# A change to a kernel

A Trainium2 kernel in raw Bass for eight cores. Each change is traced through the code before it is run; then its result is given, and at the end why.

## The inputs

From the reference program:

~~~python
D_MODEL = 1024
BATCH = 16
SEQ = 2048
DEPTH = 2
EPS = 1e-6
POOL_WINDOWS = (2, 4, 8, 16)
POOL_GROUPS = 4
POOL_DH = D_MODEL // 8
POOL_WIDTH = POOL_GROUPS * POOL_DH
CONV_WIDTH = D_MODEL // 2
CONV_K = 3
AB_IN = POOL_WIDTH + 3 * CONV_WIDTH
AB_OUT = POOL_WIDTH + CONV_WIDTH
SGU_CHUNK = 128
SGU_GROUPS = 4
SGU_DH = D_MODEL // 8
SGU_WIDTH = SGU_GROUPS * SGU_DH
SB_HEADS = 8
SB_DH = 64
SB_WIDTH = SB_HEADS * SB_DH
SB_BLOCK = 128
CD_IN = 2 * SGU_WIDTH + 3 * SB_WIDTH
CD_OUT = SGU_WIDTH + SB_WIDTH
D_FF = 4 * D_MODEL
N_AB = (DEPTH + 1) // 2
N_CD = DEPTH // 2
kernel_name = 'hybrid_pool_conv_sgu_stickbreak_trunk'
def setup_inputs(seed: int = 0) -> dict:
    key = jax.random.key(seed)
    ks = jax.random.split(key, 20)
    nrm = jax.random.normal
    f32 = jnp.float32
    res_scale = 1.0 / math.sqrt(2 * DEPTH)
    return {
        'x': nrm(ks[0], (BATCH, SEQ, D_MODEL), f32),
        'mix_norm_g': 1.0 + 0.01 * nrm(ks[1], (DEPTH, D_MODEL), f32),
        'mlp_norm_g': 1.0 + 0.01 * nrm(ks[2], (DEPTH, D_MODEL), f32),
        'ab_w_in': nrm(ks[3], (N_AB, D_MODEL, AB_IN), f32) * D_MODEL ** -0.5,
        'pool_w': nrm(ks[4], (N_AB, POOL_GROUPS, POOL_DH, POOL_DH), f32) * POOL_DH ** -0.5,
        'pool_scale': 1.0 + 0.02 * nrm(ks[5], (N_AB, POOL_GROUPS, POOL_DH), f32),
        'conv_w': nrm(ks[6], (N_AB, CONV_K, CONV_WIDTH), f32) * CONV_K ** -0.5,
        'conv_b': 0.01 * nrm(ks[7], (N_AB, CONV_WIDTH), f32),
        'ab_w_out': nrm(ks[8], (N_AB, AB_OUT, D_MODEL), f32) * AB_OUT ** -0.5 * res_scale,
        'cd_w_in': nrm(ks[9], (N_CD, D_MODEL, CD_IN), f32) * D_MODEL ** -0.5,
        'sgu_norm_g': 1.0 + 0.01 * nrm(ks[10], (N_CD, SGU_WIDTH), f32),
        'sgu_norm_b': 0.01 * nrm(ks[11], (N_CD, SGU_WIDTH), f32),
        'sgu_w': nrm(ks[12], (N_CD, SGU_GROUPS, SGU_CHUNK, SGU_CHUNK), f32) * SGU_CHUNK ** -0.5,
        'sgu_b': 1.0 + 0.01 * nrm(ks[13], (N_CD, SGU_GROUPS, SGU_CHUNK), f32),
        'cd_w_out': nrm(ks[14], (N_CD, CD_OUT, D_MODEL), f32) * CD_OUT ** -0.5 * res_scale,
        'mlp_w1': nrm(ks[15], (DEPTH, D_MODEL, D_FF), f32) * D_MODEL ** -0.5,
        'mlp_w2': nrm(ks[16], (DEPTH, D_FF, D_MODEL), f32) * D_FF ** -0.5 * res_scale,
        'final_norm_g': 1.0 + 0.01 * nrm(ks[17], (D_MODEL,), f32),
    }
~~~

## The kernel

This version passes the check below. Parts that the changes do not touch are left out, as marked.

~~~python
import contextlib
import collections
import numpy as np
import concourse.bass as bass
import concourse.mybir as mybir
from concourse.bass_utils import run_bass_kernel_spmd
F32 = mybir.dt.float32
BF16 = mybir.dt.bfloat16
AF = mybir.ActivationFunctionType
ALU = mybir.AluOpType
NCORES = 8
SEQ = 2048
D = 1024
NSEQ = 2
UT = 1024
TT = 512
# ... lines 17 to 28 left out
STAGES = (("F", 0, 0), ("M", 0, 0), ("F", 0, 1), ("M", 0, 1), ("S", 0, 0), ("F", 1, 0), ("M", 1, 0),
          ("F", 1, 1), ("M", 1, 1), ("S", 0, 1), ("S", 1, 0), ("S", 1, 1))
LAST = len(STAGES) - 1
B_L0IN, B_L0OUT, B_MLP, B_U, B_VV, B_V, B_K, B_Q, B_L1OUT = 0, 16, (24, 116), 88, 92, 96, 100, 104, 108
NBLK = 180
SQ = ((slice(0, 2), slice(2, 4), 0), (slice(4, 6), slice(6, 8), 4),
# ... lines 35 to 105 left out
    return dict(wblk=wblk, cf=cf, cb=cb, sg=sg)
class Group:
    def __init__(self, gid, n, k, m, ph, t, i, q, tick, nt, hf):
        self.gid, self.n, self.k, self.m, self.ph = gid, n, k, m, ph
        self.kind, self.s, self.u = STAGES[n]
        self.t, self.i, self.q, self.tick, self.nt, self.hf = t, i, q, tick, nt, hf
# ... lines 112 to 118 left out
def groups():
    out = []
    tick = 0
# ... lines 122 to 125 left out
    for n, (kind, s, u) in enumerate(STAGES):
# ... lines 127 to 194 left out
        self.first, self.end = c == self.nch - 1, c == 0
        self.w = [(r + e + 1) * 128 if self.first else 512 for e in range(2)]
        self.tick = None
class Plan:
    def __init__(self):
        self.groups = groups()
# ... lines 201 to 205 left out
        self.end = self.groups[-1].tick + self.groups[-1].nt
# ... lines 207 to 217 left out
    def weights(self):
# ... lines 219 to 223 left out
        for g in self.groups:
            ws = []
            for b in blocks_of(g):
                key = (g.n, b)
# ... lines 228 to 248 left out
    def attention(self):
        S = self.start
# ... lines 251 to 314 left out
        for n, (kind, s, u) in enumerate(STAGES):
# ... lines 316 to 338 left out
        self.pre = {}
# ... lines 340 to 344 left out
        for key, tick in self.norm_at.items():
# ... lines 346 to 349 left out
    def banks(self):
        self.aux_bs = {("warm",): 0, ("x", 0, 0): 1}
        bs, tn = 2, 0
        for g in self.groups:
            for tick in range(g.tick, g.tick + g.nt):
                for a in self.aux_at.get(tick, ()):
# ... lines 356 to 361 left out
                g.tn = tn
                tn += 1
        for a in self.aux_at.get(self.end, ()):
            self.aux_bs[a] = bs
            bs += 1
    def spread(self):
# ... lines 368 to 373 stand in the diff
            for t in range(2):
                for c in range(8):
                    a = self.tick_m(n, 4 + c + 8 * t)
                    self.sq_at[a].append(("r2", n, c, t))
                    if c % 2:
                        self.sum_at[a + 1].append(("r2", n, c // 2, t))
                    if c % 4 == 3:
                        self.tree_at[a + 1].append(("r2", n, c // 4, t))
            for i, (c, t, hf) in enumerate(w2_order(n)):
                if hf is not None:
                    continue
                g = self.by[(n, i + 96 + (32 if kind == "F" else 0))]
                e = g.tick + g.nt - 1
                self.sq_at[e + 1].append(("nrm", n, c, t))
                if c % 2:
                    self.sum_at[e + 1].append(("nrm", n, c // 2, t))
                if kind == "F":
                    self.spill_at[e + 2].append((n, c, t))
            for t in range(2):
                a = self.norm_at.get(("nrm", n, t))
# ... lines 394 to 399 stand in the diff
                        self.out_at[b + 1].append((n, c, t))
        for c in range(8):
            self.sq_at[XSQ + c // 2].append(("x", 0, c, 1))
        for (n, t), b in self.pre.items():
            for c in range(8):
                self.xl_at[b + 3 * c].append((n, t, 0, c))
                self.sq_at[b + 3 * c + 4].append(("pre", n, c, t))
                if c % 2:
                    self.sum_at[b + 3 * c + 5].append(("pre", n, c // 2, t))
                if c % 4 == 3:
                    self.tree_at[b + 3 * c + 6].append(("pre", n, c // 4, t))
                self.xl_at[b + 36 + 3 * c].append((n, t, 1, c))
                self.mul_at[b + 43 + 3 * c].append(("pre", n, c, t))
        for n in (0, 2, 5, 7):
            for t in range(2):
                for c in range(8):
                    a = self.start[n + 2] - 4 + 2 * (t * 8 + c) if STAGES[n + 2][0] == "F" else self.start[n + 1] + HLOAD + t * 8 + c
# ... lines 417 to 469 left out
SCAN = -1
CARRY = 1
SUB = 1
TURN = 3
WARM = 48
FILL0 = 10
# ... lines 476 to 482 stand in the diff
        return self
    def put(self, *a, **k):
        return self
    matmul = activation = tensor_tensor = tensor_scalar = scalar_tensor_tensor = tensor_tensor_scan = put
    tensor_copy = memset = bn_stats = bn_aggr = dma_start = dma_start_transpose = put
class Lane:
    def __init__(self, marks, eng):
        self.marks, self.eng, self.passed = marks, eng, {}
        self.do = Quiet() if eng is None else eng
    def wait_ge(self, name, value):
        if self.eng is not None and self.passed.get(name, 0) < value:
            self.passed[name] = value
            self.eng.wait_ge(self.marks.sems[name], value)
class Marks:
    def __init__(self):
        self.at, self.count, self.sems = {}, {}, {}
    def inc(self, name, *keys, step=1):
        self.count[name] = self.count.get(name, 0) + step
        for key in keys:
            self.at[key] = (name, self.count[name])
        return self.sems.get(name), step
    def land(self, name, *keys):
        return self.inc(name, *keys, step=16)
    def due(self, *key):
        return self.at.get(key, ("", 0)) if not self.sems else self.at[key]
    def restart(self, sems):
        self.count, self.sems = {}, sems
class Trunk:
    def __init__(self):
        nc = self.nc = bass.Bass("TRN2", target_bir_lowering=False, dynamic_dma_scratch_size=4096)
        self.P = Plan()
        self.marks = Marks()
# ... lines 515 to 519 left out
        self.oT = nc.dram_tensor("oT", [NSEQ, D, SEQ], F32, kind="ExternalOutput").ap()
# ... lines 521 to 546 left out
        self.X2 = sb("X2", [128, 8, UT], BF16)
# ... lines 548 to 556 left out
        self.ms = sb("ms", [128, 4, TT], F32)
# ... lines 558 to 567 left out
        self.Pr = sb("P", [128, NP, 2, PW], F32)
# ... lines 569 to 601 left out
    def gcol(self, j):
        return self.cf[:, j:j + 1]
    @staticmethod
    def ts(t):
        return slice(t * TT, (t + 1) * TT)
# ... lines 607 to 609 left out
    def last_mm(self, n, t=1):
        P = self.P
        if STAGES[n][0] == "M":
            return ("mm", P.by[(n, 39 if t else 38)].gid)
        return ("mm", P.gid_m(n, 111) if t else P.gid_m(n, 107))
    def before_pair(self, n, p):
        P = self.P
# ... lines 617 to 620 left out
            return None
        m = next(m for m in range(n - 1, -1, -1) if STAGES[m] == ("F", g.s, 0))
        return next((m, q) for q in range(8) if (P.by[(m, 4 * q)].i, P.by[(m, 4 * q)].t) == (g.i, 1))
    def ff(self, j):
        return (self.mix, j) if j < 8 else (self.ffB, j - 8)
    def sq_rows(self, kind):
# ... lines 627 to 633 stand in the diff
        if n in (10, 11) and c < 5:
            r = 4 + 2 * (c - 3)
            return self.X2f[:, r:r + 2, t * 256:(t + 1) * 256]
        return self.h[:, c, self.ts(t)].rearrange("p (a n) -> p a n", a=2)
    def out_buf(self, n, c, t):
        if n + 1 < len(STAGES) and STAGES[n + 1][0] == "F":
            if c % 2:
                return self.stg[:, (4 * t + c // 2) % 3, :].rearrange("p (a n) -> p a n", a=2)
            return self.X2f[:, c:c + 2, t * 256:(t + 1) * 256]
        if c % 2 == 0:
            return self.mixf[:, c:c + 2, t * 256:(t + 1) * 256]
        return self.ffBf[:, c - 1:c + 1, t * 256:(t + 1) * 256]
    def half_buf(self, c, hf):
        F = self.mixf if c < 4 else self.ffBf
        return F[:, 2 * (c % 4):2 * (c % 4) + 2, 256 + hf * 128:384 + hf * 128]
    def tensor_program(self, pe):
        P, due, inc = self.P, self.marks.due, self.marks.inc
# ... lines 651 to 657 left out
        ins.then_inc(*inc("pe_small", ("small", ("x", 0, 0))))
# ... lines 659 to 673 left out
    def pe_main(self, pe, g, half):
        P, due, inc = self.P, self.marks.due, self.marks.inc
        ts = self.ts(g.t)
# ... lines 677 to 681 left out
        if g.ph in ("xb", "gc", "pa", "gb"):
# ... lines 683 to 686 left out
            else:
                pe.wait_ge(*due("x1", g.n, 7, g.t))
# ... lines 689 to 705 left out
        if g.ph == "w2" and g.hf is not None:
            ts = slice(TT + g.hf * 256, TT + g.hf * 256 + 256)
# ... lines 708 to 728 left out
        if half == g.nt - 1:
            ins.then_inc(*inc("pe_main", ("mm", g.gid)))
    def pe_small(self, pe, a):
        P, due, inc = self.P, self.marks.due, self.marks.inc
# ... lines 733 to 750 left out
        else:
            kind, n, t = a
            cols = self.ts(t) if kind != "half" else slice(TT + t * 256, TT + t * 256 + 256)
# ... lines 754 to 756 left out
            rows = (0, 2) if kind in ("r2", "pre") else (0, 4, 2, 1)
            for i, r in enumerate(rows):
                if kind in ("r2", "pre"):
                    pe.wait_ge(*due("tree", kind, n, i, t))
                elif kind == "half" and i < 2:
                    pe.wait_ge(*due("sum", "nrm", n, i, 1))
# ... lines 763 to 765 left out
        ins.then_inc(*inc("pe_small", ("small", a)))
    def pe_logits(self, pe, x):
        due, inc = self.marks.due, self.marks.inc
# ... lines 769 to 779 left out
    def pe_value(self, pe, x):
        due, inc = self.marks.due, self.marks.inc
# ... lines 782 to 790 left out
        for j in range(4):
            q0 = j * 128 if x.first else 0
            for h in range(2):
                ins = pe.do.matmul(av[h * 64:(h + 1) * 64, q0:512],
                                lhsT=self.V[:, x.c * 4 + j, x.a * 128 + h * 64:x.a * 128 + (h + 1) * 64],
                                rhs=self.Wk[:, G % NWK, j * 2 + h, q0:512], start=x.first and j == 0, stop=x.end and j == 3, skip_group_check=True)
        ins.then_inc(*inc("pe_value", ("value", G)))
    def ao_before(self, x):
# ... lines 799 to 804 stand in the diff
            self.act_square(act, ("x", 0, c, 0))
        self.act_norm(act, ("x", 0, 0))
        for g in P.groups:
            for tick in range(g.tick, g.tick + g.nt):
                if tick == g.tick + g.nt - 1:
                    self.act_main(act, g)
# ... lines 811 to 816 stand in the diff
        ps = self.bank(g.bs)
        prev = STAGES[g.n - 1][0] if g.n else ""
        if g.ph == "xb":
            if g.q >= 2:
                act.wait_ge(*due("conv_set", g.n, g.q - 2))
            elif g.n:
                act.wait_ge(*due("gated", g.n - 1, 7) if prev == "M" else due(*self.last_mm(g.n - 1)))
            act.wait_ge(*due("mm", g.gid))
            act.do.activation(out=self.CY[g.q % 2][:], in_=ps, func=AF.Copy).then_inc(
                *inc("act_free", ("free", g.bs), ("y0", g.n, g.q)))
        elif g.ph == "pa":
            p = g.q % 2
            act.wait_ge(*due("cc", g.n, g.q))
            act.do.activation(out=self.CY[p][:], in_=self.CC[p][:, 2:514], func=AF.Identity, scale=self.gcol(52 + g.i),
                           bias=self.gcol(56 + g.i)).then_inc(*inc("act_conv", ("y1", g.n, g.q)))
            if g.q >= 2:
                act.wait_ge(*due("small", ("map", g.n, g.q - 2)))
            act.wait_ge(*due("mm", g.gid))
            act.do.activation(out=self.PA[p][:, 16:528], in_=ps, func=AF.Copy).then_inc(
                *inc("act_free", ("free", g.bs), ("pa", g.n, g.q)))
        elif g.ph == "out":
            if prev == "M":
                act.wait_ge(*due(*self.last_mm(g.n - 1)))
            elif prev == "S":
                act.wait_ge(*due("small", ("nrm", g.n - 1, g.t)))
                if g.kind == "F":
                    for c in range(0, 8, 2):
                        act.wait_ge(*due("stored", g.n - 1, c, g.t))
            act.wait_ge(*due("free", g.bs))
            act.do.activation(out=self.X2[:, g.i, ts], in_=self.h[:, g.i, ts], func=AF.Copy,
                           scale=self.gcol((8 if g.kind == "F" else 24) + g.i)).then_inc(*inc("act_x", ("x2", g.n, g.i, g.t)))
        elif g.ph == "w1" and relu_engine(g) == "act":
# ... lines 849 to 851 left out
            act.wait_ge(*due("mm", g.gid))
            act.do.activation(out=self.tmp[:, b, :], in_=ps, func=AF.Relu).then_inc(*inc("act_free", ("free", g.bs)))
            if square_engine(g) == "act":
                F, r = self.ff(g.i)
                self.ff_room(act, g)
                act.wait_ge(*due("free", g.bs))
                act.do.activation(out=F[:, r, ts], in_=self.tmp[:, b, :], func=AF.Square).then_inc(
                    *inc("act_ff", ("ff", g.n, g.q, g.i, g.t), ("tmp", g.tn)))
        elif g.ph == "w2" and g.hf is not None:
            i, odd = g.i // 2, g.i % 2
            row = range(8)[SQ[i][odd]][g.hf]
            for k in range(2):
                act.wait_ge(*due("sum", "nrm", g.n, k, 1))
            if i == 3:
                act.wait_ge(*due("sum", "half", g.n, 2, g.hf))
            act.wait_ge(*due("h2", g.n, g.i, 2 + g.hf))
            act.do.activation(out=self.X2f[:, row, 256:512], in_=self.h[:, g.i, TT + g.hf * 256:TT + g.hf * 256 + 256],
                           func=AF.Square).then_inc(*inc("act_square", ("hsq", g.i, g.hf)))
        elif g.ph == "u":
            act.wait_ge(*due(*self.last_mm(g.n - 1)))
            act.wait_ge(*due("mm", g.gid))
            act.do.activation(out=self.mix[:, g.i, ts], in_=ps, func=AF.Gelu).then_inc(
                *inc("act_free", ("free", g.bs), ("u", g.n, g.i, g.t)))
        elif g.ph == "vv":
            if g.i >= NV:
                act.wait_ge(*due("gated", g.n, g.i - NV))
            act.wait_ge(*due(*self.last_mm(g.n - 1)))
            act.wait_ge(*due("mm", g.gid))
            act.do.activation(out=self.vt[g.i % NV][:], in_=ps, func=AF.Gelu).then_inc(
                *inc("act_free", ("free", g.bs), ("vt", g.n, g.i)))
        elif g.ph == "v":
# ... lines 883 to 886 left out
            act.wait_ge(*due("mm", g.gid))
            act.do.activation(out=self.V[:, g.u * 8 + g.i, :], in_=ps, func=AF.Copy).then_inc(
                *inc("act_free", ("free", g.bs), ("V", g.s, g.u * 8 + g.i)))
        elif g.ph == "k":
            if g.s == 1:
                act.wait_ge(*due("logits", max(x.v for x in P.visits if x.s == 0)))
            act.wait_ge(*due("mm", g.gid))
            act.do.activation(out=self.kT[:, g.i, self.gs(g.u, g.t)], in_=ps, func=AF.Copy).then_inc(
                *inc("act_free", ("free", g.bs), ("kT", g.s, g.i, g.u * 2 + g.t)))
        elif g.ph == "q":
            if g.n > 1:
                act.wait_ge(*due("logits", max(x.v for x in P.visits if (x.s, x.u) < (g.s, g.u))))
            act.wait_ge(*due("mm", g.gid))
            act.do.activation(out=self.qT[:, g.i, ts], in_=ps, func=AF.Copy).then_inc(
                *inc("act_free", ("free", g.bs), ("qT", g.s, g.u, g.i, g.t)))
    def ff_room(self, eng, g):
        due = self.marks.due
        if g.q == 1:
            eng.wait_ge(*due("mm", self.P.gid_m(g.n, 62 + g.t)))
        elif g.i >= 8:
            eng.wait_ge(*due("small", ("r2", g.n, g.t)))
        elif g.n in (10, 11):
            eng.wait_ge(*due("stored", g.n - 1, g.i - g.i % 2, g.t))
        else:
            eng.wait_ge(*due("mm", self.P.gid_m(g.n, 7 + 8 * g.t)))
    def act_square(self, act, key):
        due, inc = self.marks.due, self.marks.inc
        kind, n, c, t = key
        i, odd = c // 2, c % 2
        P = self.P
# ... lines 917 to 922 left out
        elif kind == "pre":
            src = self.stg[:, (t * 16 + c) % 3, :]
            act.wait_ge(*due("mm", P.by[(n, 31)].gid))
            act.wait_ge(*due("stg", n, t, 0, c))
        elif kind == "r2":
            if STAGES[n][0] == "F":
                act.wait_ge(*due("conv_set", n, 7))
                act.wait_ge(*due("small", ("map", n, 7)))
            elif STAGES[n - 1][0] == "M":
                act.wait_ge(*due("gated", n - 1, 7))
            else:
                for k in range(1, 8, 2):
                    act.wait_ge(*due("stored", n - 1, k, t))
            act.wait_ge(*due("free", P.groups[P.gid_m(n, c + 8 * t)].bs))
        else:
            act.wait_ge(*due("mm", P.gid_m(n, 95)))
            act.wait_ge(*due("h2", n, c, t))
        act.do.activation(out=Xf[:, SQ[i][odd], t * 256:(t + 1) * 256], in_=src.rearrange("p (a n) -> p a n", a=2),
                       func=AF.Square).then_inc(*inc("act_square", ("sq", kind, n, c, t)))
    def act_norm(self, act, key):
        due, inc = self.marks.due, self.marks.inc
        kind, n, t = key
# ... lines 945 to 951 stand in the diff
        elif kind in ("nrm", "pre", "half") and key in self.norm_prev:
            act.wait_ge(*due(*self.norm_prev[key]))
        act.wait_ge(*due("small", key))
        act.do.activation(out=m, in_=ps, func=AF.Ln, scale=1.0 / D, bias=self.gcol(60)).then_inc(
            *inc("act_free", ("free", P.aux_bs[key]), ("ln", key)))
        act.wait_ge(*due("ln", key))
        act.do.activation(out=m, in_=m, func=AF.Exp, scale=-1.0 if kind == "r2" else -0.5).then_inc(*inc("act_ms", ("ms", key)))
    def act_beside(self, act, tick):
        P, due, inc = self.P, self.marks.due, self.marks.inc
        for x, e in P.sig_at.get(tick, ()):
# ... lines 962 to 964 left out
        for a in P.aux_at.get(tick, ()):
            if a[0] == "map":
# ... lines 967 to 969 left out
                act.wait_ge(*due("small", a))
                act.do.activation(out=self.mix[:, pg, self.ts(g.t)], in_=self.bank(P.aux_bs[a]), func=AF.Copy,
                               scale=self.gcol(40 + pg)).then_inc(*inc("act_free", ("free", P.aux_bs[a]), ("pool", g.n, pg, g.t)))
# ... lines 973 to 988 left out
        for key in P.sq_at.get(tick, ()):
# ... lines 990 to 993 left out
    def mix_room(self, eng, g):
        due = self.marks.due
        if g.n == 0:
            return
        if STAGES[g.n - 1][0] == "M":
            eng.wait_ge(*due("c_out", g.n - 1, g.t))
        else:
            eng.wait_ge(*due(*self.last_mm(g.n - 1)))
    def vector_program(self, dve):
        P, due, inc = self.P, self.marks.due, self.marks.inc
# ... lines 1004 to 1015 left out
        for tick in range(P.end, P.end + 10):
            self.dve_beside(dve, tick)
    def first_norm(self, dve, c, t):
        due, inc = self.marks.due, self.marks.inc
        dve.wait_ge(*due("ms", ("x", 0, t)))
        dve.wait_ge(*due("small", ("x", 0, t)))
        dve.do.scalar_tensor_tensor(out=self.X1[:, c, self.ts(t)], in0=self.h[:, c, self.ts(t)], scalar=self.gcol(c),
                                 in1=self.ms_of("x", t), op0=ALU.mult, op1=ALU.mult).then_inc(*inc("dve_x", ("x", 0, c, t)))
    def square_sum(self, eng, name, key):
        due, inc = self.marks.due, self.marks.inc
        kind, n, i, t = key
        X, Xf = self.sq_rows(kind)
        hs = slice(t * 256, (t + 1) * 256)
        eng.wait_ge(*due("sq", kind, n, 2 * i, t))
        eng.wait_ge(*due("sq", kind, n, 2 * i + 1, t))
        eng.do.tensor_tensor(out=X[:, SQ[i][2], self.ts(t)].rearrange("p (a n) -> p a n", a=2), in0=Xf[:, SQ[i][0], hs],
                          in1=Xf[:, SQ[i][1], hs], op=ALU.add).then_inc(*inc(name, ("sum", kind, n, i, t)))
    def dve_main(self, dve, g):
        P, due, inc = self.P, self.marks.due, self.marks.inc
        ts = self.ts(g.t)
        ps = self.bank(g.bs)
        p = g.q % 2
        if g.ph == "gc":
# ... lines 1039 to 1043 left out
            dve.wait_ge(*due("mm", g.gid))
            dve.do.tensor_tensor(out=self.CC[p][:, 2:514], in0=ps, in1=self.CY[p][:], op=ALU.mult).then_inc(
                *inc("dve_free", ("free", g.bs), ("cc", g.n, g.q)))
        elif g.ph == "pa":
            for k in (1, 0):
                dve.wait_ge(*due("y1" if k else "y2", g.n, g.q))
                dve.do.scalar_tensor_tensor(out=self.CY[p][:], in0=self.CC[p][:, k:k + 512], scalar=self.gcol(44 + k * 4 + g.i),
                                         in1=self.CY[p][:], op0=ALU.mult, op1=ALU.add).then_inc(
                    *inc("dve_conv", ("y2" if k else "y3", g.n, g.q)))
        elif g.ph == "gb":
            self.mix_room(dve, g)
            dve.wait_ge(*due("y3", g.n, g.q))
            dve.wait_ge(*due("mm", g.gid))
            dve.do.tensor_tensor(out=self.mix[:, 4 + g.i, ts], in0=ps, in1=self.CY[p][:], op=ALU.mult).then_inc(
                *inc("dve_free", ("free", g.bs), ("conv", g.n, g.i, g.t), ("conv_set", g.n, g.q)))
        elif g.ph == "out":
            dve.wait_ge(*due("h_in", g.n, g.i, g.t))
            if g.n in (10, 11):
                dve.wait_ge(*due("result", g.n - 1, g.i, g.t))
            dve.wait_ge(*due("mm", g.gid))
# ... lines 1064 to 1066 left out
        elif g.ph == "w1" and relu_engine(g) == "dve":
            if g.tn >= NTMP:
                dve.wait_ge(*due("tmp", g.tn - NTMP))
            dve.wait_ge(*due("mm", g.gid))
            dve.do.tensor_scalar(out=self.tmp[:, g.tn % NTMP, :], in0=ps, scalar1=0.0, scalar2=None, op0=ALU.max).then_inc(
                *inc("dve_free", ("free", g.bs)))
        elif g.ph == "w2":
            cols = slice(0, TT) if g.hf is None else slice(g.hf * 256, g.hf * 256 + 256)
            m = self.tmp[:, g.tn % NTMP, 0:cols.stop - cols.start]
            dve.wait_ge(*due("tmp", g.tn - NTMP))
            dve.wait_ge(*due("ms", ("r2", g.n, g.t)))
            dve.wait_ge(*due("mm", g.gid))
            dve.do.tensor_tensor(out=m, in0=ps[:, 0:cols.stop - cols.start], in1=self.ms[:, g.t, cols], op=ALU.mult).then_inc(
                *inc("dve_free", ("free", g.bs)))
            if add_engine(g) == "dve":
                self.add_back(dve, "dve_h", g)
            if g.hf is not None and g.i % 2:
                i = g.i // 2
                rows = [range(8)[sl][g.hf] for sl in SQ[i][0:2]]
# ... lines 1086 to 1091 stand in the diff
                                  in1=self.X2f[:, rows[1], hs], op=ALU.add).then_inc(*inc("dve_sum", ("sum", "half", g.n, i, g.hf)))
    def add_back(self, eng, name, g):
        due, inc = self.marks.due, self.marks.inc
        cols = self.ts(g.t) if g.hf is None else slice(TT + g.hf * 256, TT + g.hf * 256 + 256)
        m = self.tmp[:, g.tn % NTMP, 0:cols.stop - cols.start]
        h = self.h[:, g.i, cols]
        if g.q == 1:
            eng.wait_ge(*due("h1", g.n, g.i, g.t))
        else:
            eng.wait_ge(*due("x2", g.n, g.i, g.t))
            eng.wait_ge(*due("sq", "r2", g.n, g.i, g.t))
# ... lines 1103 to 1108 stand in the diff
            if key[0] == "pre":
                kind, n, c, t = key
                dve.wait_ge(*due("stg", n, t, 1, c))
                dve.wait_ge(*due("ms", ("pre", n, t)))
                dve.wait_ge(*due("small", ("pre", n, t)))
                dve.do.scalar_tensor_tensor(out=self.X1[:, c, self.ts(t)], in0=self.stg[:, (t * 16 + 8 + c) % 3, :], scalar=self.gcol(c),
# ... lines 1115 to 1139 stand in the diff
            for c in range(8)[4 * tick - 24:4 * tick - 20]:
                self.first_norm(dve, c, 1)
        if tick in P.half_at:
            hf, c0, c1 = P.half_at[tick]
            for c in range(c0, c1):
                dve.wait_ge(*due("ms", ("half", LAST, hf)))
# ... lines 1146 to 1152 stand in the diff
            w = 2 ** (4 - g.i)
            p = g.q % 2
            dve.wait_ge(*due("window", g.n, g.q))
            dve.do.scalar_tensor_tensor(out=self.PB[p][:], in0=self.PS[p][:, 16:528], scalar=1.0 / w, in1=self.PA[p][:, 16:528],
                                     op0=ALU.mult, op1=ALU.subtract).then_inc(
                *inc("dve_diff", ("diff0", g.n, g.q), *([] if g.u == 0 and g.t == 0 else [("diff", g.n, g.q)])))
        for x, e, h in P.scan_at.get(tick, ()):
            self.dve_scan(dve, x, e, h)
    def dve_scan(self, dve, x, e, h):
        P, due, inc = self.P, self.marks.due, self.marks.inc
# ... lines 1163 to 1183 left out
        dve.do.tensor_tensor_scan(out=pr[:, h, 0:w][:, ::-1], data0=self.ps[e][:, h * 512:h * 512 + w][:, ::-1],
                               data1=low[:, ::-1], initial=init, op0=ALU.mult, op1=ALU.max).then_inc(
            *inc("dve_scan", ("scan", x.v, e, h)))
    def dve_gating(self, dve, tick):
        P, due, inc = self.P, self.marks.due, self.marks.inc
# ... lines 1189 to 1195 left out
        for a in P.aux_at.get(tick, ()):
            if a[0] == "bias":
                dve.wait_ge(*due("small", a))
                for k in range(4):
                    gs = slice(k * 128, (k + 1) * 128)
                    dve.do.scalar_tensor_tensor(out=self.sbias[:, gs], in0=self.bank(P.aux_bs[a])[:, gs], scalar=self.gcol(68 + k),
                                             in1=self.sgst[:, 1024 + k * 128:1152 + k * 128], op0=ALU.mult, op1=ALU.add).then_inc(
                        *inc("dve_free", ("free", P.aux_bs[a]), ("sbias",)))
            if a[0] == "sgu":
# ... lines 1205 to 1208 left out
                dve.wait_ge(*due("small", a))
                for k in range(4):
                    gs = slice(k * 128, (k + 1) * 128)
                    dve.do.scalar_tensor_tensor(out=self.vt[v][:, gs], in0=ps[:, gs], scalar=self.gcol(64 + k), in1=self.sbias[:, gs],
                                             op0=ALU.mult, op1=ALU.add).then_inc(
# ... lines 1214 to 1218 left out
                dve.do.tensor_tensor(out=self.mix[:, 0:4, ns], in0=self.vt[v][:].rearrange("p (g t) -> p g t", g=4),
                                  in1=self.mix[:, 0:4, ns], op=ALU.mult).then_inc(*inc("dve_gate", ("gated", n, i)))
        g = self.vv_of.get(tick - 2)
        if g is not None:
            v = g.i % NV
            dve.wait_ge(*due("rstd", g.n, g.i))
            dve.do.tensor_scalar(out=self.vn[v][:], in0=self.vt[v][:], scalar1=self.st6[:, v, 6:7], scalar2=self.st6[:, v, 7:8],
                              op0=ALU.subtract, op1=ALU.mult).then_inc(*inc("dve_vn", ("vn", g.n, g.i)))
        if tick == self.bias_tick - 2:
            dve.wait_ge(*due("sg"))
            dve.do.tensor_tensor(out=self.wmt[:], in0=self.sgst[:, 0:512], in1=self.sgst[:, 512:1024], op=ALU.mult).then_inc(
                *inc("dve_const", ("wmt",)))
    def gpsimd_program(self, pool):
        P, due, inc, land = self.P, self.marks.due, self.marks.inc, self.marks.land
        for x in P.loads[0:RING]:
# ... lines 1234 to 1239 left out
            if x["pos"] == 3:
                pool.do.dma_start(out=self.cb[:, 640:1280], in_=self.cb_d).then_inc(*land("dma_cb", ("cb",)))
# ... lines 1242 to 1247 left out
        for tick in range(P.end, P.end + 10):
            self.pool_beside(pool, tick)
    def load_fresh(self, pool, x):
        land = self.marks.land
        pool.do.dma_start(out=self.ring[:, x["slot"], :], in_=self.wblk[x["b"]]).then_inc(
            *land("dma_fresh%d" % x["slot"], ("ring", x["pos"])))
    def pool_main(self, pool, g):
        P, due, inc = self.P, self.marks.due, self.marks.inc
# ... lines 1256 to 1261 left out
        elif g.ph == "w1" and square_engine(g) == "pool":
            F, r = self.ff(g.i)
# ... lines 1264 to 1266 left out
            pool.do.tensor_tensor(out=F[:, r, self.ts(g.t)], in0=m, in1=m, op=ALU.mult).then_inc(
# ... lines 1268 to 1271 left out
        P, due = self.P, self.marks.due
# ... lines 1273 to 1278 left out
    def pool_edge(self, pool, g):
        due, inc = self.marks.due, self.marks.inc
# ... lines 1281 to 1285 left out
        elif g.n:
            pool.wait_ge(*due("gated", g.n - 1, 7) if STAGES[g.n - 1][0] == "M" else due(*self.last_mm(g.n - 1)))
# ... lines 1288 to 1292 left out
    def pool_window(self, pool, g):
        due, inc = self.marks.due, self.marks.inc
# ... lines 1295 to 1301 left out
        pool.do.tensor_copy(out=self.haloC[:, g.i, :], in_=self.CC[p][:, 512:514]).then_inc(*inc("pool_halo", ("halo_out", g.n, g.q)))
# ... lines 1303 to 1311 left out
        pool.do.tensor_copy(out=self.haloA[:, pg, :], in_=A[:, 512:528]).then_inc(*inc("pool_halo", ("edge_out", g.n, g.q)))
# ... lines 1313 to 1325 left out
        if seq0:
# ... lines 1327 to 1329 left out
            pool.do.tensor_tensor(out=tmp, in0=S1[:, 16:32], in1=self.cf[:, 80 + pg * 16:96 + pg * 16], op=ALU.mult).then_inc(
                *inc("pool_window", ("window", g.n, g.q)))
    def pool_beside(self, pool, tick):
        P, due, inc = self.P, self.marks.due, self.marks.inc
# ... lines 1334 to 1348 left out
        if g is not None:
            r = self.st6[:, g.i % NV, 7:8]
            pool.wait_ge(*due("var", g.n, g.i))
            pool.do.tensor_tensor(out=r, in0=r, in1=self.gcol(60), op=ALU.add).then_inc(*inc("pool_rstd", ("eps", g.n, g.i)))
            pool.wait_ge(*due("eps", g.n, g.i))
            pool.do.tensor_tensor(out=r, in0=r, in1=self.gcol(61), op=ALU.pow).then_inc(*inc("pool_rstd", ("rstd", g.n, g.i)))
# ... lines 1355 to 1361 left out
        for key in P.sum_at.get(tick, ()):
            self.square_sum(pool, "pool_sum", key)
        for kind, n, i, t in P.tree_at.get(tick, ()):
            X = self.sq_rows(kind)[0]
            ts = self.ts(t)
            a, b = ((0, 4), (2, 1))[i]
            pool.wait_ge(*due("sum", kind, n, 2 * i, t))
            pool.wait_ge(*due("sum", kind, n, 2 * i + 1, t))
            pool.do.tensor_tensor(out=X[:, a, ts], in0=X[:, a, ts], in1=X[:, b, ts], op=ALU.add).then_inc(
                *inc("pool_sum", ("tree", kind, n, i, t)))
    def sync_program(self, sp):
        P, due, land = self.P, self.marks.due, self.marks.land
        sp.do.dma_start(out=self.cf[:], in_=self.cf_d).then_inc(*land("dma_cf", ("cf",)))
        for t in range(2):
# ... lines 1376 to 1382 stand in the diff
            self.sp_weights(sp, g)
        for tick in range(P.end, P.end + 10):
            self.sp_beside(sp, tick)
        for key in self.results:
            sp.wait_ge(*due(*key))
    def load_h(self, sp, n, c, t):
        kind, s, u = STAGES[n]
        src = (self.xT if kind == "F" else self.hsp)[s, c * 128:(c + 1) * 128, self.gs(u, t)]
        sp.do.dma_start(out=self.staged(n, c, t), in_=src.rearrange("p (a n) -> p a n", a=2)).then_inc(
            *self.marks.land("dma_h%d_%d" % (c, t), ("h_in", n, c, t)))
    def sp_weights(self, sp, g):
        P, due, land = self.P, self.marks.due, self.marks.land
        for x in P.keep_at.get(g.gid, ()):
            sp.wait_ge(*due("ring", x["pos"]))
            sp.do.dma_start(out=self.wbf[x["b"]], in_=self.ring[:, x["slot"], :]).then_inc(
                *land("dma_keep%d" % x["slot"], ("kept", x["pos"])))
# ... lines 1399 to 1406 left out
    def sp_beside(self, sp, tick):
        P, due, land = self.P, self.marks.due, self.marks.land
# ... lines 1409 to 1422 left out
        for n, c, t in P.out_at.get(tick, ()):
            kind, s, u = STAGES[n]
            sp.wait_ge(*due("result", n, c, t))
            sp.do.dma_start(out=self.oT[s, c * 128:(c + 1) * 128, self.gs(u, t)].rearrange("p (a n) -> p a n", a=2),
                         in_=self.out_buf(n, c, t)).then_inc(*land("dma_out%d_%d" % (c, t), ("stored", n, c, t)))
        for n, c, t in P.hl_at.get(tick, ()):
            kind, s, u = STAGES[n]
            if STAGES[n - 1][0] == "M":
                sp.wait_ge(*due("xm", n - 1, c, t))
                sp.wait_ge(*due("spilled", n - 2, c, t))
            elif n in (10, 11) and c < 3:
# ... lines 1434 to 1437 left out
                else:
                    sp.wait_ge(*due("x1", 7, 7, 1))
            elif n in (10, 11) and c < 5:
                sp.wait_ge(*due("small", ("nrm", n - 1, t)))
            else:
                sp.wait_ge(*due("result", n - 1, c, t))
# ... lines 1444 to 1446 left out
        for n, c, t in P.spill_at.get(tick, ()):
            kind, s, u = STAGES[n]
            sp.wait_ge(*due("h2", n, c, t))
            sp.do.dma_start(out=self.hsp[s, c * 128:(c + 1) * 128, self.gs(u, t)], in_=self.h[:, c, self.ts(t)]).then_inc(
                *land("dma_spill%d_%d" % (c, t), ("spilled", n, c, t)))
        for n, t, way, c in P.xl_at.get(tick, ()):
            kind, s, u = STAGES[NEXT_F[n]]
            k = t * 16 + way * 8 + c
            if k >= 3:
                b = k - 3
                t0, w0, c0 = b // 16, b // 8 % 2, b % 8
                sp.wait_ge(*(due("x1", NEXT_F[n], c0, t0) if w0 else due("sq", "pre", n, c0, t0)))
            elif n:
                sp.wait_ge(*due("x1", n, 7, 1))
                if n == 5:
                    for e in range(1, 8, 2):
                        sp.wait_ge(*due("stored", 4, e, 1))
# ... lines 1464 to 1466 left out
        if m is not None:
# ... lines 1468 to 1471 left out
            sp.do.dma_start(out=self.csp[s, :, :, self.gs(u, t)].rearrange("g p n -> p g n"), in_=self.mix[:, 0:4, self.ts(t)]).then_inc(
                *land("dma_c%d" % t, ("c_out", n, t)))
        for n, t, a in P.ml_at.get(tick, ()):
            kind, s, u = STAGES[n]
            X = self.X1 if n in (10, 11) else self.mix
            if n in (4, 9):
                sp.wait_ge(*due(*self.last_mm(n - 2)))
            elif n == 10:
                sp.wait_ge(*due("mm", P.by[(7, 31)].gid))
            else:
                sp.wait_ge(*due("mm", P.gid_m(10, 7 + 8 * t)))
            if a is None:
                cm = next(k for k in range(len(STAGES)) if STAGES[k] == ("M", s, u))
                sp.wait_ge(*due("c_out", cm, t))
                sp.do.dma_start(out=X[:, 0:4, self.ts(t)], in_=self.csp[s, :, :, self.gs(u, t)].rearrange("g p n -> p g n")).then_inc(
                    *land("dma_cin%d" % t, ("c_in", n, t)))
            else:
                sp.wait_ge(*due("ao_out", P.ao[(s, u, a, t)]))
# ... lines 1490 to 1503 stand in the diff
    def tables(self):
        P = self.P
# ... lines 1506 to 1512 stand in the diff
        order = [k for k in sorted(P.norm_at, key=P.norm_at.get) if k[0] == "pre"]
        for a, b in zip(order, order[1:]):
            self.norm_prev[b] = ("x1", NEXT_F[a[1]], 7, a[2])
        self.results = [("stored", n, c, t) for n, (kind, s, u) in enumerate(STAGES) if kind == "S" for c in range(8) for t in range(2)
                        if (n, t) != (LAST, 1)] + [("stored_half", c, hf) for c in range(8) for hf in range(2)]
    def build(self):
        nc, marks = self.nc, self.marks
# ... lines 1520 to 1524 left out
        with contextlib.ExitStack() as st:
            marks.restart({name: st.enter_context(nc.semaphore(name)) for name in names})
            block = st.enter_context(nc.Block())
            block.tensor(lambda eng: self.tensor_program(Lane(marks, eng)))
# ... lines 1529 to 1551 left out
~~~

## The check

Each version is built for the chip and then run in the instruction-level simulator with its race detector on. The run must end, and the outputs must be finite and agree with the reference within bounds. A version can fail by a data race, a semaphore race, a deadlock, NaN or inf, wrong values, a read of memory that it has not written, or a refusal by the build. The simulator fills memory that was never written with NaN and refuses most reads of bytes that still belong to an earlier tile.

## Change 1, to the kernel above

~~~diff
--- before.py
+++ after.py
@@ -368,6 +368,7 @@
         tab = lambda: collections.defaultdict(list)
         self.sq_at, self.sum_at, self.tree_at, self.mul_at = tab(), tab(), tab(), tab()
         self.xl_at, self.hl_at, self.spill_at, self.out_at, self.ml_at, self.dsp_at = tab(), tab(), tab(), tab(), tab(), tab()
+        self.late_at = tab()
         for n, (kind, s, u) in enumerate(STAGES):
             if kind == "M":
                 continue
@@ -394,6 +395,10 @@
                 if a is None:
                     continue
                 for c in sorted(range(8), key=lambda c: self.place(n, c)):
+                    if n == LAST and c in LATE:
+                        self.late_at[self.groups[-1].gid].append((n, c, t))
+                        self.out_at[self.end].append((n, c, t))
+                        continue
                     b = a + 1 + (c if n == 4 and t == 1 else self.place(n, c) // (MULS[t] if kind == "S" and n != LAST else 3))
                     self.mul_at[b].append((n, c, t))
                     if kind == "S":
@@ -476,7 +481,8 @@
 FILLX = 2
 FILLW = 3
 XSQ = 1
-MULS = (3, 3)
+MULS = (2, 3)
+LATE = (6, 7)
 NEXT_F = {0: 2, 2: 5, 5: 7}
 class Quiet:
     def then_inc(self, sem, step):
@@ -627,7 +633,7 @@
         return {"r2": (self.ffB, self.ffBf), "nrm": (self.X2, self.X2f), "half": (self.X2, self.X2f),
                 "pre": (self.X1, self.X1f), "x": (self.X1, self.X1f)}[kind]
     def ms_of(self, kind, t):
-        return self.ms[:, {"r2": t, "nrm": 2, "pre": 3, "x": 2 + t, "half": 2 + t}[kind], :]
+        return self.ms[:, {"r2": t, "nrm": 2, "pre": 3, "x": 2 + t, "half": 3}[kind], :]
     def staged(self, n, c, t):
         if n in (10, 11) and c < 3:
             return self.stg[:, c, :].rearrange("p (a n) -> p a n", a=2)
@@ -799,6 +805,8 @@
         return self.P.ao[(x.s, x.u, x.a, x.tq)] - 1
     def scalar_program(self, act):
         P, due, inc = self.P, self.marks.due, self.marks.inc
+        for c in range(1, 8, 2):
+            self.load_h(act, 0, c, 0)
         act.wait_ge(*due("cf"))
         act.do.activation(out=self.rtmp[:, 0, 0:1], in_=self.cf[:, 72:73], func=AF.Ln).then_inc(*inc("act_warm", ("act_warm",)))
         for c in range(8):
@@ -811,6 +819,8 @@
                 self.act_beside(act, tick)
         for tick in range(P.end, P.end + 10):
             self.act_beside(act, tick)
+        for hf in range(2):
+            self.store_halves(act, hf, range(1, 8, 2))
     def act_main(self, act, g):
         P, due, inc = self.P, self.marks.due, self.marks.inc
         ts = self.ts(g.t)
@@ -945,7 +955,7 @@
         P = self.P
         cols = slice(0, 256) if kind == "half" else slice(0, TT)
         ps = self.bank(P.aux_bs[key])[:, cols]
-        m = self.ms_of(kind, t)[:, cols]
+        m = self.ms_of(kind, t)[:, slice(t * 256, t * 256 + 256) if kind == "half" else cols]
         if kind == "r2" and n > 0:
             pn = max(k for k in range(n) if STAGES[k][0] != "M")
             act.wait_ge(*due("free", P.groups[self.last_mm(pn, t)[1]].bs))
@@ -1086,6 +1096,8 @@
                 hs = slice(256, 512)
                 dve.wait_ge(*due("hsq", g.i - 1, g.hf))
                 dve.wait_ge(*due("hsq", g.i, g.hf))
+                for key in self.P.late_at.get(g.gid, ()):
+                    self.dve_result(dve, key)
                 if g.hf:
                     dve.wait_ge(*due("sum", "half", g.n, i, 0))
                 dve.do.tensor_tensor(out=self.X2[:, SQ[i][2], TT + g.hf * 256:TT + g.hf * 256 + 256], in0=self.X2f[:, rows[0], hs],
@@ -1103,6 +1115,27 @@
         eng.wait_ge(*due("free", g.bs))
         eng.do.tensor_tensor(out=h, in0=m, in1=h, op=ALU.add).then_inc(
             *inc(name, ("tmp", g.tn), (("h1", "h2")[g.q], g.n, g.i, g.t if g.hf is None else 2 + g.hf)))
+    def dve_result(self, dve, key):
+        due, inc = self.marks.due, self.marks.inc
+        n, c, t = key
+        m = self.ms_of("nrm", t)
+        dve.wait_ge(*due("ms", ("nrm", n, t)))
+        dve.wait_ge(*due("small", ("nrm", n, t)))
+        dve.wait_ge(*due("h2", n, c, t))
+        if STAGES[n][0] == "F":
+            dve.do.scalar_tensor_tensor(out=self.X2[:, c, self.ts(t)], in0=self.h[:, c, self.ts(t)], scalar=self.gcol(16 + c),
+                                     in1=m, op0=ALU.mult, op1=ALU.mult).then_inc(*inc("dve_x", ("xm", n + 1, c, t)))
+        else:
+            if n + 1 < len(STAGES) and STAGES[n + 1][0] == "F":
+                if c % 2 and 4 * t + c // 2 >= 3:
+                    k = 4 * t + c // 2 - 3
+                    dve.wait_ge(*due("stored", n, 2 * (k % 4) + 1, k // 4))
+            else:
+                dve.wait_ge(*due(*self.last_mm(n, t)))
+            a = dict(in0=self.h[:, c, self.ts(t)].rearrange("p (a n) -> p a n", a=2), scalar=self.gcol(32 + c),
+                     in1=m.rearrange("p (a n) -> p a n", a=2))
+            dve.do.scalar_tensor_tensor(out=self.out_buf(n, c, t), op0=ALU.mult, op1=ALU.mult, **a).then_inc(
+                *inc("dve_out", ("result", n, c, t)))
     def dve_beside(self, dve, tick):
         P, due, inc = self.P, self.marks.due, self.marks.inc
         for key in P.mul_at.get(tick, ()):
@@ -1115,25 +1148,7 @@
                                          in1=self.ms_of("pre", t), op0=ALU.mult, op1=ALU.mult).then_inc(
                     *inc("dve_x", ("x1", NEXT_F[n], c, t)))
                 continue
-            n, c, t = key
-            m = self.ms_of("nrm", t)
-            dve.wait_ge(*due("ms", ("nrm", n, t)))
-            dve.wait_ge(*due("small", ("nrm", n, t)))
-            dve.wait_ge(*due("h2", n, c, t))
-            if STAGES[n][0] == "F":
-                dve.do.scalar_tensor_tensor(out=self.X2[:, c, self.ts(t)], in0=self.h[:, c, self.ts(t)], scalar=self.gcol(16 + c),
-                                         in1=m, op0=ALU.mult, op1=ALU.mult).then_inc(*inc("dve_x", ("xm", n + 1, c, t)))
-            else:
-                if n + 1 < len(STAGES) and STAGES[n + 1][0] == "F":
-                    if c % 2 and 4 * t + c // 2 >= 3:
-                        k = 4 * t + c // 2 - 3
-                        dve.wait_ge(*due("stored", n, 2 * (k % 4) + 1, k // 4))
-                else:
-                    dve.wait_ge(*due(*self.last_mm(n, t)))
-                a = dict(in0=self.h[:, c, self.ts(t)].rearrange("p (a n) -> p a n", a=2), scalar=self.gcol(32 + c),
-                         in1=m.rearrange("p (a n) -> p a n", a=2))
-                dve.do.scalar_tensor_tensor(out=self.out_buf(n, c, t), op0=ALU.mult, op1=ALU.mult, **a).then_inc(
-                    *inc("dve_out", ("result", n, c, t)))
+            self.dve_result(dve, key)
         if XSQ <= tick < XSQ + 4:
             self.square_sum(dve, "dve_sum", ("x", 0, tick - XSQ, 1))
         if tick in (6, 7):
@@ -1146,7 +1161,7 @@
                 dve.wait_ge(*due("mm", P.groups[-1].gid - 4 + 4 * hf))
                 dve.do.scalar_tensor_tensor(out=self.half_buf(c, hf), scalar=self.gcol(32 + c), op0=ALU.mult,
                                          in0=self.h[:, c, TT + hf * 256:TT + hf * 256 + 256].rearrange("p (a n) -> p a n", a=2),
-                                         in1=self.ms_of("half", hf)[:, 0:256].rearrange("p (a n) -> p a n", a=2),
+                                         in1=self.ms_of("half", hf)[:, hf * 256:hf * 256 + 256].rearrange("p (a n) -> p a n", a=2),
                                          op1=ALU.mult).then_inc(*inc("dve_out", ("result_half", c, hf)))
         self.dve_gating(dve, tick)
         for g in P.pb_at.get(tick, ()):
@@ -1376,7 +1391,8 @@
             for c in range(8):
                 if t == 1 and c in (0, 3):
                     sp.wait_ge(*due("ring", (1, 2)[c // 3]))
-                self.load_h(sp, 0, c, t)
+                if t or c % 2 == 0:
+                    self.load_h(sp, 0, c, t)
         for g in P.groups:
             for tick in range(g.tick, g.tick + g.nt):
                 self.sp_beside(sp, tick)
@@ -1490,14 +1506,16 @@
                 sp.do.dma_start(out=X[:, 4 + a, self.ts(t)], in_=self.dspl[s, a, :, self.gs(u, t)]).then_inc(
                     *land("dma_din%d_%d" % (a, t), ("d_in", n, t, a)))
         if tick in P.half_at:
-            hf, c0, c1 = P.half_at[tick]
-            kind, s, u = STAGES[LAST]
-            for c in range(c0, c1):
-                sp.wait_ge(*due("result_half", c, hf))
-                sp.do.dma_start(out=self.oT[s, c * 128:(c + 1) * 128, u * UT + TT + hf * 256:u * UT + TT + hf * 256 + 256].rearrange("p (a n) -> p a n", a=2),
-                             in_=self.half_buf(c, hf)).then_inc(*land("dma_spill%d_%d" % (c, hf), ("stored_half", c, hf)))
+            self.store_halves(sp, P.half_at[tick][0], range(0, 8, 2))
         if tick == 1:
             sp.do.dma_start(out=self.sgst[:], in_=self.sg_d).then_inc(*land("dma_sg", ("sg",)))
+    def store_halves(self, eng, hf, rows):
+        due, land = self.marks.due, self.marks.land
+        kind, s, u = STAGES[LAST]
+        for c in rows:
+            eng.wait_ge(*due("result_half", c, hf))
+            eng.do.dma_start(out=self.oT[s, c * 128:(c + 1) * 128, u * UT + TT + hf * 256:u * UT + TT + hf * 256 + 256].rearrange("p (a n) -> p a n", a=2),
+                         in_=self.half_buf(c, hf)).then_inc(*land("dma_spill%d_%d" % (c, hf), ("stored_half", c, hf)))
     def spill_of(self, n):
         kind, s, u = STAGES[n]
         return (next(k for k in range(len(STAGES)) if STAGES[k] == ("F", s, u)),)
@@ -1506,7 +1524,7 @@
         self.vv_of = {g.tick: g for g in P.groups if g.ph == "vv"}
         self.bias_tick = next(t for t, xs in P.aux_at.items() if ("bias",) in xs)
         self.c_tick = {P.start[n] + 19 + 9 * t: (n, t) for n in range(len(STAGES)) if STAGES[n][0] == "M" for t in range(2)}
-        self.norm_prev = {("nrm", 0, 0): ("x", 0, 7, 0), ("pre", 0, 0): ("x", 0, 7, 1), ("half", LAST, 0): ("result", LAST, 7, 0)}
+        self.norm_prev = {("nrm", 0, 0): ("x", 0, 7, 0), ("pre", 0, 0): ("x", 0, 7, 1), ("half", LAST, 0): ("x1", 7, 7, 1)}
         order = [k for k in sorted(P.norm_at, key=P.norm_at.get) if k[0] == "nrm"]
         for a, b in zip(order, order[1:]):
             self.norm_prev[b] = ("xm", a[1] + 1, 7, a[2]) if STAGES[a[1]][0] == "F" else ("result", a[1], 7, a[2])
~~~

### Trace

1. Hunks in diff order.
- `spread`: new table `late_at`. For `n == LAST` and c in `LATE`, the product moves from `mul_at` to `late_at[last gid]`, and its store to `out_at[self.end]`.
- Constants: `MULS` (3, 3) becomes (2, 3); `LATE = (6, 7)`.
- `ms_of`: "half" moves from row 2 + t to row 3 of `ms`.
- `scalar_program`: the Activation queue issues `load_h` for stage 0, odd c, t = 0, semaphores `dma_h1_0`, `dma_h3_0`, `dma_h5_0`, `dma_h7_0`; at its end it issues `store_halves` for odd c, semaphores `dma_spill1_0` to `dma_spill7_1`.
- `act_norm`: half t writes columns t*256 to t*256+256 of row 3.
- `dve_main`: the late results are placed before the last half sum.
- `dve_result`: the old body of `dve_beside`, moved into a method.
- `dve_beside`: calls it; half products read row 3 at hf*256.
- `sync_program`: drops the loads of odd c at t = 0; `sp_beside` stores even halves only, through `store_halves`.
- `tables`: half 0 waits on `("x1", 7, 7, 1)` instead of `("result", LAST, 7, 0)`.

2. `ms` row 3. Does half 0 overwrite a live statistic? Row 3 holds ("x", 0, 1), then the "pre" norms. The last "pre" of the table is for n = 5, t = 1, as `NEXT_F[5]` is 7, and its last reader is the product `("x1", 7, 7, 1)` on Vector. `norm_prev[("half", LAST, 0)]` is exactly that mark. Half 1 uses columns 256:512 of the row, whose older readers are also finished by that wait, made earlier on the same engine's queue. The two halves do not touch the same bytes. The reader slice `hf * 256:hf * 256 + 256` matches the writer's slice. This closes, and row 2 stays with ("nrm", 11, 0) for the late products.

3. Late products. Keys (11, 6, 0) and (11, 7, 0) run at the last group, g.i = 7, hf = 1 as `P.groups[-1].gid - 4 + 4 * hf` implies for the halves. `g.i % 2` is true, so the branch with `late_at` is reached, provided the last group is indeed the odd one; `w2_order` is left out. `dve_result` waits on `ms`, `small`, `h2` and `last_mm(11, 0)`, all of work before the last group. Destinations: c = 6 gives `mixf[:, 6:8, 0:256]`, c = 7 gives `ffBf[:, 6:8, 0:256]`. `half_buf(3, hf)` is `mixf` rows 6:8 from column 256, and `half_buf(7, hf)` is `ffBf` rows 6:8 from column 256, so no overlap. Stores go out at `P.end`, which the sync tail visits, and wait on `("result", n, c, t)`. Closed.

4. `MULS[0] = 2` only shortens the tick spacing for t = 0 of the S stages other than the last. The products still wait on `ms`, `small`, `h2` and their buffers. The tick arithmetic orders instructions; at p // 2 for p from 0 to 7 the offsets are 0 to 3. Whether a later tick in a left-out line depends on that is not visible; no printed line fails.

5. DMAs on the Activation queue. The Trainium skill states that a plain DMA may be issued from ACT and then runs as HWDGE, so the operand and engine are legal. The views are those that `load_h` and the old store loop used, in the same dtype.

6. Counting. `Marks.inc` keeps one count per semaphore name: `self.count[name] = self.count.get(name, 0) + step`, and records `self.at[key] = (name, self.count[name])`. That count advances in the order in which Python traces the programs, each whole program in turn, not in run order. Is a name now incremented by two programs whose trace order disagrees with run order?

7. First name, `dma_spill1_0`. The sync program uses it for spills: `land("dma_spill%d_%d" % (c, t), ("spilled", n, c, t))`, for F stages n = 0, 2, 5, 7. The Activation program now uses it for `("stored_half", 1, 0)`. In run order the spills come first and the half last. If the scalar program is traced before the sync program, the marks are: stored_half = 16, spilled 0 = 32, spilled 2 = 48, spilled 5 = 64, spilled 7 = 80. The run makes the semaphore 16 after spill 0.

8. Who waits there? In `hl_at`, for an S or F stage behind an M stage: `sp.wait_ge(*due("spilled", n - 2, c, t))`. The first such stage is n = 2 (`for n in (0, 2, 5, 7)` fills the loads of n + 2, and `STAGES[1]` is M). For c = 1, t = 0 the sync queue waits for `dma_spill1_0` >= 32. Only spill 0 has incremented it: 16. The next increment is the spill of n = 2, issued by the same sync queue behind this wait, and it needs h2 of stage 2, which needs the h load being held. The other contributor, the Activation half store, stands at the end of the kernel and waits on `result_half`. Neither can arrive. c = 0 is unaffected, since even rows stay with sync alone.

9. The trace order beyond `block.tensor(...)` is left out. Does the opposite order save it? If sync is traced before scalar, `dma_spill` counts agree with the run again: spills 16 to 64, half 80. But then `dma_h1_0` is examined. `load_h` has `self.xT if kind == "F" else self.hsp`, so it also serves later stages on the sync queue under the same name, with the call itself in lines left out of `sp_beside`. Those loads would take 16, 32 and so on, and the stage 0 load by Activation would get the last, highest value. The wait of `h_in` for stage 0, odd c, would then ask for increments that only later stages make. The first square or add on that row never passes, and those later stages depend on it.

10. So `dma_h` needs scalar traced first, because its Activation increment is the earliest, and `dma_spill` needs sync traced first, because its Activation increment is the latest. One order of two whole programs cannot give both. Correct values from `restart` are not possible either: it clears `count` and keeps `at`, and the second pass counts in the same manner.

11. Could the wait pass by accident instead, giving a race or wrong values? A count that is too high for run order only makes a wait longer. `stored_half` = 16 would be too low and pass early in the final wait of sync, but that point is reached only after the stage 2 wait, which never passes. A semaphore race with the Activation increment on `dma_spill1_0` would need that increment to be issued; it is issued only at the end, which is never reached.

12. Ranking. The certain failure is the sync queue standing at `dma_spill1_0` >= 32 before loading row 1 of stage 2 (or, with the other trace order, an early wait on `dma_h1_0`). Tensor, Vector and Scalar then run out of input and stop in turn. The `ms`, late product and buffer changes close. The forecast is a hang on every schedule.

Verdict before the run: it deadlocks (chance of passing: 4 in 100).

### Result

The version deadlocked.

~~~text
DeadlockException: Deadlock detected!
simulate(): machine quiescent with 5 timeline(s) still parked — deadlock:
  Core 0: PE waits for SP, SP waits for ACT, ACT waits for PE.
  Core 0: PE is stuck at I-2554 (EventSemaphore, just before kernel.py:734): dma_ring8 (Sem202) is 0 and must be >= 16. SP I-29638 (DMACopy, kernel.py:1421) would add 16, but comes 8 instructions after I-29630, where SP is stuck; 36 more instructions would add to it.
  Core 0: SP is stuck at I-29630 (EventSemaphore, just before kernel.py:1407): dma_spill1_0 (Sem118) is 16 and must be >= 32. ACT I-21200 (DMACopy, kernel.py:1517) would add 16, but comes 4316 instructions after I-16884, where ACT is stuck; 3 more instructions would add to it.
  Core 0: ACT is stuck at I-16884 (EventSemaphore, just before kernel.py:835): pe_main (Sem101) is 200 and must be >= 201. PE I-2562 (Matmult, kernel.py:734) would add 1, but comes 8 instructions after I-2554, where PE is stuck; 987 more instructions would add to it.
  Core 0: PL is stuck at I-26208 (EventSemaphore, just before kernel.py:1267): dma_keep4 (Sem194) is 16 and must be >= 32. SP I-29674 (DMACopy, kernel.py:1413) would add 16, but comes 44 instructions after I-29630, where SP is stuck; 13 more instructions would add to it.
  Core 0: DVE is stuck at I-21794 (EventSemaphore, just before kernel.py:1055): pool_halo (Sem146) is 45 and must be >= 47. PL I-26214 (TensorCopy, kernel.py:1317) would add 1, but comes 6 instructions after I-26208, where PL is stuck; 82 more instructions would add to it.
~~~

## Trying a fix

Steps 7 and 8 found this: SP holds `dma_spill1_0` (Sem118) at 16 and needs 32, and ACT's DMACopy I-21200, the other 16, lies behind PE's wait on SP. A repair must give Activation's half stores their run-order mark, 80, and leave the counts of the spills alone. Fresh names would spend semaphores.

~~~diff
--- before.py
+++ after.py
@@ -1511,10 +1511,13 @@
             sp.do.dma_start(out=self.sgst[:], in_=self.sg_d).then_inc(*land("dma_sg", ("sg",)))
     def store_halves(self, eng, hf, rows):
-        due, land = self.marks.due, self.marks.land
+        due, marks = self.marks.due, self.marks
         kind, s, u = STAGES[LAST]
+        total = 16 * (1 + sum(stage[0] == "F" for stage in STAGES))
         for c in rows:
+            name = "dma_spill%d_%d" % (c, hf)
+            marks.at[("stored_half", c, hf)] = (name, total)
             eng.wait_ge(*due("result_half", c, hf))
             eng.do.dma_start(out=self.oT[s, c * 128:(c + 1) * 128, u * UT + TT + hf * 256:u * UT + TT + hf * 256 + 256].rearrange("p (a n) -> p a n", a=2),
-                         in_=self.half_buf(c, hf)).then_inc(*land("dma_spill%d_%d" % (c, hf), ("stored_half", c, hf)))
+                         in_=self.half_buf(c, hf)).then_inc(marks.sems.get(name), 16)
     def spill_of(self, n):
         kind, s, u = STAGES[n]
~~~

The four F stages now mark their spills 16, 32, 48 and 64, and each half store ends its semaphore at 80. SP waits for every spill before the h loads on which the last stage rests, so the late increment is ordered after them. No name is added, and `dma_h` already agrees with scalar traced first. The risk is a fault hidden behind the early stop, in the late products or the tighter `MULS`; the trace found none in printed lines. Chance of passing: 80 in 100.

The patched version passed the check.

The run confirms the cause and shows that the mark of 80 is reached; the patched version was not run on a chip. It cures the fault, adds no wait and keeps the Activation stores. It gives up the automatic count: `total` is set by hand and assumes one spill per F stage on each name. "A repair must give" 80 is too strong: a name that Activation alone raises, chosen in `store_halves`, would do, at 16 per odd store. The new `MULS` is not "tighter": a divisor of 2 places two products on a tick where 3 placed three, so they spread over more ticks. No run tested a hunk alone.

## Why change 1 failed

One count is kept for a semaphore that two queues raise: `self.count[name] = self.count.get(name, 0) + step` hands out wait values in the order of tracing. The rule comes from the code; the message confirms it. Before the change, sync issued every half store after its spills, which protected the count. A chip's SP would wait on the same unreachable value and hang too (not run).

The trace in hindsight. The verdict before the run was right. Steps 7 and 8 decided it.

Step 4 is wrong where it says that `MULS[0] = 2` "only shortens the tick spacing". In `self.place(n, c) // MULS[t]` the divisor is the number of products per tick. With 3 the eight products have offsets 0 to 2, and with 2 they have 0 to 3, as the step itself counts. They are spread over four ticks instead of three. The slip does not touch the cause.

Step 9 is true of the trace order it assumes, but that order did not occur: "would then ask for increments that only later stages make" holds only if sync is traced first, and the 32 that SP asks of `dma_spill1_0` shows Activation numbered first. With that order the `dma_h` loads of stage 0 that Activation issues get 16 and are issued first. Step 10 is true too: "One order of two whole programs cannot give both" while both names are shared and both are counted in tracing order. The patched version leaves `dma_h` as it was and takes only the half stores out of the count, so `dma_h` was no second fault. Step 7's order rested on left-out lines; the result settles it. The closures of `ms` row 3 and the late products are borne out by the patched version's pass, though no run tested them alone.

To carry over. When a DMA moves to another queue but keeps its semaphore name, and wait values are counted while the programs are traced one after another, compare the tracing order of that name's increments with their run order.
